# A change to a kernel

A Trainium2 kernel in raw Bass. Each change is traced through the code before it is run; then its result is given, and at the end why.

## The inputs

From the reference program:

~~~python
D_MODEL = 1024
BATCH = 1
SEQ = 256
DEPTH = 2
CHUNK = 64
Q_BLOCK = 128
N_MIXERS = 2
EPS = 1e-6
A_HEADS = 8
A_LAT = 128
IDX_HEADS = 8
IDX_DIM = 64
TOPK_MAX = 256
A_Q_COLS = A_HEADS * A_LAT
A_IN_COLS = A_Q_COLS + A_LAT + IDX_HEADS * IDX_DIM + IDX_DIM + IDX_HEADS
B_HEADS = D_MODEL // 256
B_DK = D_MODEL // B_HEADS
B_DV = 2 * B_DK
B_IN_COLS = 2 * D_MODEL + 2 * (B_HEADS * B_DV)
ROPE_BASE = 10000.0
D_FF = 2816
CONV_W = 3
N_A = (DEPTH + N_MIXERS - 1) // N_MIXERS
N_B = DEPTH // N_MIXERS
DEPTH_2 = 1
D_INNER = 2 * D_MODEL
SSD_HEAD_DIM = 64
SSD_HEADS = D_INNER // SSD_HEAD_DIM
SSD_GROUPS = 4
SSD_HEADS_PER_GROUP = SSD_HEADS // SSD_GROUPS
SSD_STATE = 128
CONV_WIDTH = 4
CHUNK_2 = 128
XBC_WIDTH = D_INNER + 2 * SSD_GROUPS * SSD_STATE
DT_MIN = 0.001
DT_MAX = 0.1
POOL_WINDOWS = (2, 4, 8, 16)
POOL_GROUPS = len(POOL_WINDOWS)
POOL_WIDTH = D_MODEL
POOL_GROUP_WIDTH = POOL_WIDTH // POOL_GROUPS
N_BRANCHES = 2
D_FF_2 = 4 * D_MODEL
N_MOD = 6
NORM_EPS = 1e-5
def setup_inputs(seed=0):
    out = dict(first_inputs(seed))
    for name, value in second_inputs(seed + 1).items():
        if name != "x":
            out[name + "_2"] = value
    return out
def setup_inputs(seed=0):
    import zlib
    import numpy as np
    out = dict(_drawn_inputs(seed))
    spreads = {}
    factors = {'a_q_g': 8.0,
     'a_k_g': 7.49,
     'b_out_g': 5.631,
     'f_conv_b': 4.674,
     'b_ada_2': 3.62,
     'norm_mix_w_2': 2.911,
     'conv_b_2': 36.677,
     'd_skip_2': 156.948,
     'ssd_norm_w_2': 5.224,
     'norm_mlp_w_2': 3.694}
    for name, (base, spread) in spreads.items():
        noise = np.random.default_rng([zlib.crc32(name.encode()), seed]).standard_normal(out[name].shape)
        drawn = base * np.exp(spread * noise) if base else spread * noise
        out[name] = __import__('jax').numpy.asarray(drawn.astype(out[name].dtype))
    for name, factor in factors.items():
        out[name] = (out[name] * factor).astype(out[name].dtype)
    return out
~~~

## The kernel

This version passes the check below. Parts that the changes do not touch are left out, as marked.

~~~python
from contextlib import ExitStack
import numpy as np
import concourse.bass as bass
from concourse import mybir
F32 = mybir.dt.float32
F32R = mybir.dt.float32r
BF16 = mybir.dt.bfloat16
ALU = mybir.AluOpType
ACT = mybir.ActivationFunctionType
AX = mybir.AxisListType
P = 128
SEQ, DM = 256, 1024
NT = DM // P
NB = SEQ // P
# ... lines 15 to 50 left out
_widths = [("ident", P), ("ones", P), ("halves", 2), ("dup", P), ("cos", SEQ), ("sin", SEQ), ("decay", HEADS_B * SEEN),
# ... lines 52 to 56 left out
def val(base, it=None, step=0):
# ... lines 58 to 60 left out
        self.eng, self.sem, self.n, self.it, self.per = eng, sem, 0, None, 0
# ... lines 62 to 66 left out
        self.it, self.per, self.start = it, per, self.n
    def leave(self, turns):
        assert self.n - self.start == self.per, (self.n - self.start, self.per)
        self.n, self.it, self.per = self.start + self.per * turns, None, 0
def build(nc, x, stream, ada, c_rows, params, consts, out):
    ctx = ExitStack()
    with ctx:
# ... lines 74 to 100 left out
        arena = sb("arena", [P, ARENA])
        ps = ctx.enter_context(nc.psum_tensor("ps", [P, 8, 512], F32))
# ... lines 103 to 116 left out
        ident, ones = const("ident", P), const("ones", P)
# ... lines 118 to 140 left out
        def split_hi(act, s, it=None, ds=0):
# ... lines 142 to 145 left out
        def split_lo(dve, s, it=None, ds=0):
# ... lines 147 to 149 left out
        def slab_ready(pe, s, it=None, ds=0):
# ... lines 151 to 155 left out
        def slab_gemm(pe, s, o, hi, lo, it=None, ds=0, first=True, last=True, each=None):
# ... lines 157 to 174 left out
        def both_slab(pe, s, bank, both, it=None, ds=0, first=True, last=True):
# ... lines 176 to 181 left out
        def down_slab(pe, s, hi, lo, first, last, it=None, ds=0):
# ... lines 183 to 250 left out
        def row_root(act, r, sums, at, bank, n, eps, it=None):
            act.wait_ge(sums, at)
            act.activation(row_y, ps[:, bank, 0:SEQ], ACT.Abs_reciprocal_sqrt, bias=eps_cols[eps], scale=1.0 / n).then_inc(root_ready, 1)
        def row_inv(dve, step, r, bank, n, eps, o, done, it=None):
# ... lines 255 to 268 left out
        def vec_inv(dve, step, v, eps):
# ... lines 270 to 272 left out
            step(dve.tensor_scalar(diag[:, 0], ident, inv_tok[:, 0:1], None, ALU.mult))
            dve.tensor_scalar(diag[:, 1], ident, inv_tok[:, 1:2], None, ALU.mult).then_inc(diag_ready, 1)
# ... lines 275 to 292 left out
        def hi_ahead(act, s, it=None, ds=0):
            if s < SLABS:
                split_hi(act, s, it, ds)
        def lo_ahead(dve, s, it=None, ds=0):
# ... lines 297 to 343 left out
        def dot(dve, i, o, it=None, loads=0):
# ... lines 345 to 386 left out
        def attention_pe(pe):
# ... lines 388 to 393 left out
            for m in range(NT):
                if m in (0, 4):
                    pe.wait_ge(x_in if m == 0 else x_in_2, 16)
                for b in range(NB):
                    mm = pe.transpose(x_part(m)[:, b * P:(b + 1) * P], x_tok[:, b, m * P:(m + 1) * P], ident)
# ... lines 399 to 405 left out
            def key_sums(n):
# ... lines 407 to 409 left out
                for b in range(NB):
# ... lines 411 to 413 left out
                    elif n == 1:
                        pe.matmul(ps[:, 6, 2 + b:3 + b], key_squares[0:IDX_DIM, 1, t], ones[0:IDX_DIM, 0:1], start=True, stop=True)
                        mm = pe.matmul(ps[:, 6, 32 + 8 * b:40 + 8 * b], kw_f[64:72, t], con[64:72, CC["ident"] + 64:CC["ident"] + 72],
# ... lines 417 to 457 left out
            for b in range(NB):
                mm = pe.transpose(ps[:, 2, b * P:(b + 1) * P], c_f[:, b * P:(b + 1) * P], ident)
# ... lines 460 to 487 left out
            def turn(h):
# ... lines 489 to 491 left out
                for c in range(3):
                    mm = pe.transpose(ps[:, 6, c * P:(c + 1) * P], prob[:, h % 2, c * P:(c + 1) * P], ident)
# ... lines 494 to 525 left out
        def attention_act(act):
# ... lines 527 to 620 left out
            act.activation(table_probe[:, 2:3], ident[:, 0:1], ACT.Exp).then_inc(act_step, 1)
# ... lines 622 to 642 left out
        def attention_vec(dve, step):
# ... lines 644 to 683 left out
            for i in range(4):
                ins = dve.tensor_scalar(diag[:, i], ident, rs_root[:, i:i + 1], inv_tok[:, i % 2:i % 2 + 1], ALU.mult, ALU.mult)
# ... lines 686 to 835 left out
        def ffn_act(act, L, s0, v, next_gain):
# ... lines 837 to 853 left out
            def pair(p, it=None):
# ... lines 855 to 859 left out
                if p == 0:
                    norm_root(act, v, EPS_A)
                    act.activation(table_probe[:, 5 + L:6 + L], ident[:, 0:1], ACT.Silu).then_inc(act_step, 1)
# ... lines 863 to 965 left out
            for p in range(2 + UNROLL * LATER, FF_PAIRS):
                pair(p)
            add_down(dve, s0 + 3 * FF_PAIRS, v + 1, next_gain, 1 + L)
        def down_sum(dve, end, j, used):
            if j < 3:
                dve.wait_ge(down_done, 3 * end + j + 1)
            else:
                dve.wait_ge(w_used, used)
        def add_down(dve, used, v, g, end):
            for j in range(NT // 2):
                down_sum(dve, end, j, used)
                dve.tensor_tensor(res[:, 2 * j:2 * j + 2].rearrange("p m t -> p (m t)"), res[:, 2 * j:2 * j + 2].rearrange("p m t -> p (m t)"),
                                  ps[:, j, :], ALU.add).then_inc(res_ready, 2)
                if g and j:
                    vec_prep(dve, v, 2 * j - 2, g)
                    vec_prep(dve, v, 2 * j - 1, g)
            if g:
                vec_prep(dve, v, NT - 2, g)
                vec_prep(dve, v, NT - 1, g)
        HEAD = 12
        def per_head(n, per, h, it):
            return val(n + per * h, it, per)
        DOT_AT = (2, 4, 5, 6, 8, 9)
        assert len(DOT_AT) == HEAD_DOTS
        top[0] = 0
        cos_i, sin_i = area(SEQ), area(SEQ)
        q_rot, k_rot = area(2, SEQ), area(2, SEQ)
        v_tok = area(NB, 512)
        g_b = area(4, SEQ)
        decayed = area(SEEN)
        turn_t = area(4, SEQ)
        inv_r = k_rot[:, 0]
        y_n, y_b = q_rot, turn_t
        assert top[0] <= ada_base
        g_taken, ret_taken = sem("g_taken"), sem("ret_taken")
        rot_ready, qk_ready, decayed_ready, v_ready = (sem(n) for n in ("rot_ready", "qk_ready", "decayed_ready", "v_ready"))
        ret_ready, ret_sq, ret_sum, ret_inv = (sem(n) for n in ("ret_ready", "ret_sq", "ret_sum", "ret_inv"))
        g_silu, y_ready, y_hi, y_operand = sem("g_silu"), sem("y_ready"), sem("y_hi"), sem("y_operand")
        def retention_pe(pe):
            def v_slab(s, i, it):
                slab_ready(pe, s, it, HEAD)
                for kk in range(2):
                    k = 2 * i + kk
                    w = slice(kk * 512, (kk + 1) * 512)
                    for b in range(NB):
                        t = slice(b * P, (b + 1) * P)
                        mm = mm3(pe, ps[:, 4 + b, :], a_hi[:, k, t], a_lo[:, k, t], w_hi[:, s % RING, w], w_lo[:, s % RING, w],
                                 k == 0, k == NT - 1)
                mm.then_inc(w_used, 1)
            def scores(h, it):
                pe.wait_ge(rot_ready, per_head(2, 2, h, it))
                for b in range(NB):
                    for d in range(2):
                        mm = pe.matmul(ps[:, 7, b * SEQ:b * SEQ + SEQ - b * P], k_rot[:, d, b * P:(b + 1) * P], q_rot[:, d, b * P:SEQ],
                                       start=(d == 0), stop=(d == 1))
                mm.then_inc(qk_ready, 1)
            def weigh(h, it):
                pe.wait_ge(decayed_ready, per_head(1, 1, h, it))
                pe.wait_ge(v_ready, per_head(2, 2, h, it))
                for e in range(4):
                    o = ps[:, 4 + e // 2, (e % 2) * SEQ:(e % 2 + 1) * SEQ]
                    c = slice(e * P, (e + 1) * P)
                    pe.matmul(o[:, 0:P], v_tok[:, 0, c], decayed[:, 0:P], start=True, stop=True)
                    pe.matmul(o[:, P:SEQ], v_tok[:, 0, c], decayed[:, P:SEQ], start=True, stop=False)
                    pe.matmul(o[:, P:SEQ], v_tok[:, 1, c], decayed[:, SEQ:SEEN], start=False, stop=True).then_inc(ret_ready, 1)
            def sums(h, it):
                pe.wait_ge(sq_added, per_head(ADDED_RET + 2, 2, h, it))
                pe.matmul(ps[:, 7, 0:SEQ], ones, sq[:, 0], start=True, stop=True).then_inc(ret_sum, 1)
# ... lines 1034 to 1041 stand in the diff
                        v_slab(own, j - 4, it)
                    elif h == 0 and j == 0:
                        two_slabs(pe, own, [ps[:, i, 0:SEQ] for i in range(2)], a_hi, a_lo, ready(a_ready, 2 * NT)(pe))
                    elif h or j > 1:
                        slab_gemm(pe, own, ps[:, j % 4, 0:SEQ], a_hi, a_lo, it, HEAD)
                    if h == 0 and j == 2:
                        sum_added(pe, 2)
                    if h == 0 and j == 3:
                        spread_inv(pe, 2)
                    if j == 6:
                        scores(h, it)
                    if j == 8:
                        weigh(h, it)
                    if j == 10:
                        sums(h, it)
            head(0)
            with pe.Fori(0, HEADS_B - 1) as it:
                head(1, it)
            def tile_of(n):
                def each(k):
                    pe.wait_ge(y_operand, n + k + 1)
                return each
            out_pe(pe, S_BOUT, True, b_hi, b_lo, res_ready, 3 * NT, (tile_of(0), tile_of(NT)))
        def retention_act(act):
            def head(h, it=None):
                def silu(n):
                    act.wait_ge(g_taken, per_head(2 + n, 4, h, it))
                    act.activation(g_b[:, n], g_b[:, n], ACT.Silu).then_inc(g_silu, 1)
                for j in range(12):
                    s = S_B + HEAD * h + j
                    split_hi(act, s + 4, it, HEAD)
                    if h == 0 and j == 2:
                        act_inv(act, 2)
                    if j == 7:
                        act.wait_ge(w_used, val(s + 1, it, HEAD))
                        for b in range(NB):
                            act.activation(v_tok[:, b], ps[:, 4 + b, :], ACT.Copy, scale=inv_tok[:, b:b + 1]).then_inc(v_ready, 1)
                    if j == 9:
                        for i in range(2):
                            act.wait_ge(ret_ready, per_head(2 * i + 2, 4, h, it))
                            act.activation(sq[:, 2 * i:2 * i + 2].rearrange("p m t -> p (m t)"), ps[:, 4 + i, :], ACT.Square).then_inc(ret_sq, 1)
                    if j == 11:
                        row_root(act, RS_RET + h, ret_sum, per_head(1, 1, h, it), 7, 512, EPS_A, it)
                for n in range(4):
                    silu(n)
                for e in range(4):
                    act.wait_ge(y_ready, per_head(e + 1, 4, h, it))
                    o = slice(e, e + 1) if it is None else bass.ds(it * 4 + 4 * h + e, 1)
                    act.activation(b_hi[:, o].rearrange("p a t -> p (a t)"), y_b[:, e], ACT.Copy).then_inc(y_hi, 1)
            head(0)
            with act.Fori(0, HEADS_B - 1) as it:
                head(1, it)
            out_act(act, S_BOUT, 2, 3, "ffn_g1")
        def retention_vec(dve, step):
            add_pairs(dve, 2)
            def tables():
                vec_inv(dve, step, 2, EPS_A)
                split_lo(dve, S_B + 5)
                dve.wait_ge(inv_ready, 2)
                dve.wait_ge(tables_in, 32)
                dve.tensor_tensor(cos_i, const("cos", SEQ), inv[:, :], ALU.mult).then_inc(g_taken, 1)
                dve.tensor_tensor(sin_i, const("sin", SEQ), inv[:, :], ALU.mult).then_inc(ret_taken, 1)
                dve.wait_ge(ret_taken, 1)
            def head(h, it=None):
                def rotary(o, bank, used):
                    dve.wait_ge(w_used, val(used, it, HEAD))
                    for n, (x_h, table) in enumerate([(0, cos_i), (1, sin_i), (0, sin_i), (1, cos_i)]):
# ... lines 1109 to 1112 left out
                for j in range(12):
# ... lines 1114 to 1123 left out
                    if j == 3:
                        dve.wait_ge(rot_ready, per_head(1, 2, h, it))
                        rotary(k_rot, 2, s + 1)
                    if j == 7:
                        dve.wait_ge(qk_ready, per_head(1, 1, h, it))
                        dve.tensor_tensor(decayed, ps[:, 7, 0:SEEN], const("decay", SEEN) if it is None else con[:, bass.ds(it * SEEN + CC["decay"] + SEEN * h, SEEN)],
                                          ALU.mult).then_inc(decayed_ready, 1)
                    if j == 10:
                        dve.wait_ge(ret_sq, per_head(2, 2, h, it))
# ... lines 1133 to 1135 left out
                    if j >= 8:
                        dve.wait_ge(w_used, val(s + 1, it, HEAD))
                        dve.tensor_tensor(g_b[:, j - 8], ps[:, j - 8, 0:SEQ], inv[:, :], ALU.mult).then_inc(g_taken, 1)
                dve.wait_ge(ret_inv, per_head(1, 1, h, it))
                def y_lo(e):
                    dve.wait_ge(y_hi, per_head(e + 1, 4, h, it))
# ... lines 1142 to 1147 left out
                for e in range(4):
# ... lines 1149 to 1151 left out
                    dve.wait_ge(ret_taken, per_head(2 + e, 4, h, it))
                    dve.wait_ge(g_silu, per_head(e + 1, 4, h, it))
# ... lines 1154 to 1157 left out
                dve.wait_ge(y_operand, per_head(4, 4, h, it))
# ... lines 1159 to 1209 left out
        cv = area(6, SEQ)
# ... lines 1211 to 1229 left out
        gates = area(2 * NT, SEQ)
        top[0] = 0
        merged = area(2, SEQ)
        part, low_part = area(2, 2, SEQ), area(2, 2, SEQ)
        assert top[0] <= tail
        win = [cv[:, 0:2], cv[:, 2:4]]
        dt_x_ready, dt_e_ready, decay_a, dt_ready = sem("dt_x_ready"), sem("dt_e_ready"), sem("decay_a"), sem("dt_ready")
        tap_done, conv_done, act_done, z_done, u_done = (sem(n) for n in ("tap_done", "conv_done", "act_done", "z_done", "u_done"))
        cb_ready, cb_masked, own_ready, own_copied = sem("cb_ready"), sem("cb_masked"), sem("own_ready"), sem("own_copied")
        x_turned, x_tok_ready = sem("x_turned"), sem("x_tok_ready")
        rows_stored, rows_landed, first_gaps, gap_ready, exp_done, seen_ready, y_done = (
            sem(n) for n in ("rows_stored", "rows_landed", "first_gaps", "gap_ready", "exp_done", "seen_ready", "y_done"))
        yz_ready, ysq_ready, ysum_ready, inv_s_ready = (sem(n) for n in ("yz_ready", "ysq_ready", "ysum_ready", "inv_s_ready"))
        z_silu, yn_ready, yhi_ready, yssd_ready = sem("z_silu"), sem("yn_ready"), sem("yhi_ready"), sem("yssd_ready")
        gate_ready, pooled_ready, pooled_hi, pooled_operand = (sem(n) for n in ("gate_ready", "pooled_ready", "pooled_hi", "pooled_operand"))
        pw_ready, pw_hi, pw_operand = sem("pw_ready"), sem("pw_hi"), sem("pw_operand")
        parts_ready, merged_ready, merged_hi, merged_operand = (sem(n) for n in ("parts_ready", "merged_ready", "merged_hi", "merged_operand"))
        low_parts, parts_gated = sem("low_parts"), sem("parts_gated")
        POOL_AT = (1, 4, 6, 9)
        def gate_at(m):
            return S_GATE + m + (2 if m >= GATES_FIRST else 0)
        def in_group(n, per, g, it):
            return val(n + per * g, it, per)
        def ssd_pe(pe):
            for k in range(NT):
                sum_squares(pe, 4, k)
            two_slabs(pe, S_DT, [ps[:, 4, 0:SEQ], ps[:, 0, 0:SEQ]], a_hi, a_lo, ready(a_ready, 4 * NT)(pe))
            def slab(j, g, it):
                if j < 2 and g:
                    pe.wait_ge(z_done, in_group(j + 3, 4, g - 1, it))
                elif 2 <= j < 4 and g:
                    pe.wait_ge(u_done, in_group(j - 1, 2, g - 1, it))
                elif 4 <= j < 10:
                    pe.wait_ge(conv_done, in_group(j - 3, 6, g, it))
                elif j >= 10:
                    pe.wait_ge(z_done, in_group(j - 9, 4, g, it))
                slab_gemm(pe, S_GRP + GRP * g + j, ps[:, j % 4, 0:SEQ], a_hi, a_lo, it, GRP)
            def tail_sums(g, it):
                pe.wait_ge(sq_added, in_group(ADDED_SSD + 2, 2, g, it))
                pe.matmul(ps[:, 5, 0:SEQ], ones, sq[:, 0], start=True, stop=True).then_inc(ysum_ready, 1)
            def group(g, it=None):
                def products():
                    if g:
                        pe.wait_ge(yz_ready, in_group(1, 1, g - 1, it))
                    else:
                        pe.wait_ge(dt_x_ready, 1)
                    pe.wait_ge(act_done, in_group(2, 6, g, it))
                    for b in range(NB):
                        mm = pe.matmul(ps[:, 4, b * SEQ:b * SEQ + SEQ - b * P], cv[:, 0, b * P:(b + 1) * P], cv[:, 1, b * P:SEQ],
                                       start=True, stop=True)
                    mm.then_inc(cb_ready, 1)
                def turn_steps():
                    pe.wait_ge(dt_x_ready, 1)
                    for b in range(NB):
                        mm = pe.matmul(ps[:, 5, SSD_HEADS * b:SSD_HEADS * (b + 1)], dt_x[0:SSD_HEADS, b * P:(b + 1) * P],
                                       con[0:SSD_HEADS, CC["ident"]:CC["ident"] + SSD_HEADS], start=True, stop=True)
                    mm.then_inc(own_ready, 1)
                def running():
                    pe.wait_ge(dt_x_ready, 3)
                    pe.matmul(ps[0:SSD_HEADS, 5, SEQ:2 * SEQ], dt_tok[:, 0], steps, start=True, stop=False)
                    pe.matmul(ps[0:SSD_HEADS, 5, SEQ + P:2 * SEQ], dt_tok[:, 1], steps[:, 0:P], start=False, stop=True).then_inc(own_ready, 1)
                def own():
                    pe.wait_ge(dt_ready, 1)
                    for b in range(NB):
                        pe.matmul(ps[:, 5, SSD_HEADS * (2 + b):SSD_HEADS * (3 + b)], cum[0:SSD_HEADS, b * P:(b + 1) * P],
                                  con[0:SSD_HEADS, CC["ident"]:CC["ident"] + SSD_HEADS], start=True, stop=True)
                    for k in range(2):
# ... lines 1297 to 1311 stand in the diff
                        pe.wait_ge(x_tok_ready, in_group(2, 2, g, it))
                    if q == 2:
                        pe.wait_ge(cb_masked, in_group(1, 1, g, it))
                    pair = (2 * q, 2 * q + 1)
                    o = [ps[SSD_P * i:SSD_P * (i + 1), 7 if q < 2 else 4, (q % 2) * SEQ:(q % 2 + 1) * SEQ] for i in range(2)]
                    for i, j in enumerate(pair):
                        pe.matmul(o[i], x_tok2[:, 0, j * SSD_P:(j + 1) * SSD_P], seen[j % 4][:, 0:SEQ], start=True, stop=False)
                    for i, j in enumerate(pair):
                        pe.matmul(o[i][:, P:SEQ], x_tok2[:, 1, j * SSD_P:(j + 1) * SSD_P], seen[j % 4][:, SEQ:SEEN],
                                  start=False, stop=True).then_inc(y_done, 1)
                for j in range(GRP):
                    if j or g:
                        slab(j, g, it)
                    if j == 2 and g:
                        tail_sums(g - 1, it)
                    if j == 4:
                        products()
                    if j == 0 and not g:
                        turn_steps()
                    if j == 3 and not g:
                        running()
                    if j == 4 and not g:
# ... lines 1334 to 1341 stand in the diff
            def pools():
                pe.wait_ge(pooled_operand, GROUPS)
                pe.wait_ge(yssd_ready, GROUPS)
                for a in range(2):
                    s = S_POOL + a
                    slab_ready(pe, s)
                    for n in range(4):
                        for k in range(2):
                            t = slice((2 * n + k) * P, (2 * n + k + 1) * P)
                            i = 4 * a + 2 * (n // 2) + k
                            mm = mm3(pe, ps[:, 4 + 2 * a + n // 2, (n % 2) * SEQ:(n % 2 + 1) * SEQ], w_hi[:, s % RING, t], w_lo[:, s % RING, t],
                                     c_hi[:, i], c_lo[:, i], k == 0, k == 1)
                    mm.then_inc(w_used, 1)
            for m in range(2 * NT):
                if m == GATES_FIRST:
                    pools()
                if m < 2:
                    pe.wait_ge(z_done, 4 * GROUPS)
                elif m < 4:
                    pe.wait_ge(u_done, 2 * GROUPS)
                else:
                    pe.wait_ge(gate_ready, m - 3)
                slab_gemm(pe, gate_at(m), ps[:, m % 4, 0:SEQ], a_hi, a_lo)
                if m == 2:
                    tail_sums(GROUPS - 1, None)
            pe.wait_ge(gate_ready, 2 * NT)
            pe.wait_ge(pw_operand, NT)
            pe.sem_inc(parts_ready, 2)
            def merge_tile(m, it=None):
                pe.wait_ge(parts_ready, val(m + 1, it, 2))
                s, bank = S_MERGE + 3 * m, 2 * (m % 2)
                if m < NT - 1:
                    both_slab(pe, s, bank, b_both, it, 6, last=False)
                    both_slab(pe, s + 1, bank, b_both[:, NT:2 * NT], it, 6, first=False)
                    both_slab(pe, s + 2, bank + 1, c_both[:, :, :, 0:SEQ], it, 6)
                else:
                    slab_gemm(pe, s, ps[:, bank, 0:SEQ], b_hi, b_lo, last=False)
                    slab_gemm(pe, s + 1, ps[:, bank, 0:SEQ], b_hi[:, NT:2 * NT], b_lo[:, NT:2 * NT], first=False)
                    slab_gemm(pe, s + 2, ps[:, bank + 1, 0:SEQ], c_hi, c_lo)
            with pe.Fori(0, NT // 2 - 1) as it:
                for m in range(2):
                    merge_tile(m, it)
            for m in range(NT - 2, NT):
                merge_tile(m)
            out_pe(pe, S_WOUT, False, a_hi, a_lo, res_ready, 5 * NT, (ready(merged_operand, 0)(pe),))
        def ssd_act(act):
            mod_act(act)
            act.activation(c_hi_wide[:, :, SEQ:SEQ + 2], mlp_shift, ACT.Copy).then_inc(shift_hi, 1)
            hi_ahead(act, S_DT + 4)
            act.activation(neg_a[0:SSD_HEADS, :], pcol("a_log", 0, SSD_HEADS), ACT.Exp).then_inc(decay_a, 1)
            def tail(j, g, it):
                if j == 1:
                    act.wait_ge(yz_ready, in_group(1, 1, g, it))
                    act.activation(sq[:, 0:4], z_s, ACT.Square).then_inc(ysq_ready, 1)
                if j == 3:
                    row_root(act, RS_SSD + g, ysum_ready, in_group(1, 1, g, it), 5, 512, EPS_B, it)
                if j == 6:
                    act.wait_ge(yn_ready, in_group(1, 1, g, it))
                    o = slice(4 * g, 4 * g + 4) if it is None else bass.ds(it * 4 + 4 * g, 4)
                    act.activation(b_hi[:, o], y_f, ACT.Copy).then_inc(yhi_ready, 1)
            def group(g, it=None):
                def prm(t, j):
                    c = COL["grp"] + 38 * g + 5 * t + j
                    return par[:, c:c + 1] if it is None else par[:, bass.ds(it * 38 + c, 1)]
                def used(j):
                    act.wait_ge(w_used, val(S_GRP + GRP * g + j + 1, it, GRP))
                def silu(j):
                    act.wait_ge(conv_done, in_group(j + 1, 6, g, it))
                    act.activation(cv[:, j], cv[:, j], ACT.Silu).then_inc(act_done, 1)
                def gaps(k):
                    for b in range(NB):
                        c = slice(0, SEQ) if b == 0 else slice(SEQ, SEEN)
                        h = GROUP_HEADS * g + k
                        h = slice(h, h + 1) if it is None else bass.ds(it * GROUP_HEADS + h, 1)
                        row = cum_all[:, k, b * P:SEQ] if g else ps[:, 7, k * SEQ + b * P:(k + 1) * SEQ]
                        act.activation(seen[k % 4][:, c], row, ACT.Relu, bias=cum_tok[:, b, h], scale=-1.0).then_inc(first_gaps, 1)
                def exps(k):
                    if k < 2:
                        act.wait_ge(first_gaps, in_group(2 * k + 2, 4, g, it))
                    else:
                        act.wait_ge(gap_ready, in_group(2 * k - 2, 12, g, it))
                    act.activation(seen[k % 4], seen[k % 4], ACT.Exp, scale=-1.0 if k < 2 else 1.0).then_inc(exp_done, 1)
                def first_distances():
                    if g:
                        act.wait_ge(rows_landed, in_group(16, 16, g, it))
                    else:
                        act.wait_ge(own_copied, 1)
                    gaps(0)
                    gaps(1)
                def decays(k):
                    exps(k)
                    exps(k + 1)
                def gate_silu():
                    act.wait_ge(z_done, in_group(4, 4, g, it))
                    act.activation(z_s, z_s, ACT.Silu).then_inc(z_silu, 1)
                for j in range(GRP):
                    if g and j != 6:
                        tail(j, g - 1, it)
                    split_hi(act, S_GRP + GRP * g + j + 4, it, GRP)
                    if j == 6:
# ... lines 1442 to 1450 stand in the diff
                    used(j)
                    if j < 6:
                        act.activation(cv[:, j], ps[:, j % 4, 0:SEQ], ACT.Identity, bias=prm(j, 4), scale=prm(j, 3)).then_inc(tap_done, 1)
                        if j == 0 and not g:
                            act.wait_ge(dt_x_ready, 2)
                            act.activation(dt_e, dt_e, ACT.Exp, scale=-1.0).then_inc(dt_e_ready, 1)
                    elif j < 10:
                        act.activation(z_s[:, j - 6], ps[:, j % 4, 0:SEQ], ACT.Copy).then_inc(z_done, 1)
                    else:
                        o = u_f[:, 2 * g + j - 10] if it is None else u_f[:, bass.ds(it * 2 + 2 * g + j - 10, 1)].rearrange("p a t -> p (a t)")
                        act.activation(o, ps[:, j % 4, 0:SEQ], ACT.Copy).then_inc(u_done, 1)
                    if 1 <= j < 6:
                        silu(j - 1)
            group(0)
            with act.Fori(0, GROUPS - 1) as it:
                group(1, it)
            def pools():
                for a in range(2):
                    hi_ahead(act, S_POOL + a + 4)
                    act.wait_ge(w_used, S_POOL + a + 1)
                    for n in range(4):
                        act.activation(sq[:, 4 * a + n], ps[:, 4 + 2 * a + n // 2, (n % 2) * SEQ:(n % 2 + 1) * SEQ], ACT.Copy,
                                       scale=pcol("pool_scale", 4 * a + n)).then_inc(pw_ready, 1)
                    act.wait_ge(pw_ready, 4 * a + 4)
                    act.activation(c_hi[:, 4 * a:4 * a + 4], sq[:, 4 * a:4 * a + 4], ACT.Copy).then_inc(pw_hi, 1)
            for m in range(2 * NT):
                if m == GATES_FIRST:
                    pools()
                tail(m, GROUPS - 1, None)
                hi_ahead(act, gate_at(m) + 4)
                act.wait_ge(w_used, gate_at(m) + 1)
                if m == NT:
                    act.wait_ge(yssd_ready, GROUPS)
                act.activation(gates[:, (m + NT) % (2 * NT)], ps[:, m % 4, 0:SEQ], ACT.Sigmoid).then_inc(gate_ready, 1)
                if m - 1 in POOL_AT:
                    g = POOL_AT.index(m - 1)
                    act.wait_ge(pooled_ready, g + 1)
                    act.activation(c_hi[:, 2 * g:2 * g + 2], win_of(g), ACT.Copy).then_inc(pooled_hi, 1)
            def merge_tile(m, it=None):
                for n in range(3):
                    split_hi(act, S_MERGE + 3 * m + n + 4, it, 6)
                if m < NT - 1:
                    act.wait_ge(w_used, val(S_MERGE + 3 * m + 3, it, 6))
                    for n in range(2):
                        ins = act.activation(low_part[:, m % 2, n], ps[:, 2 * (m % 2) + n, SEQ:2 * SEQ], ACT.Copy)
                    ins.then_inc(low_parts, 1)
                act.wait_ge(merged_ready, val(m + 1, it, 2))
                o = a_hi[:, m] if it is None else a_hi[:, bass.ds(it * 2 + m, 1)].rearrange("p a t -> p (a t)")
                act.activation(o, merged[:, m % 2], ACT.Copy).then_inc(merged_hi, 1)
            with act.Fori(0, NT // 2 - 1) as it:
                for m in range(2):
                    merge_tile(m, it)
            for m in range(NT - 2, NT):
                merge_tile(m)
            load_root_table(act, 5)
            for m in range(NT):
                hi_ahead(act, S_WOUT + m + 4)
                act.wait_ge(res_ready, NT * 5 + m + 1)
                act.activation(c_hi[:, m], res[:, m], ACT.Copy, scale=eff_scale[:, 1, m:m + 1]).then_inc(a_hi_ready, 1)
                square(act, 5, m)
        def win_of(g):
            return win[g % 2]
        def ssd_vec(dve, step):
            dve.tensor_scalar(steps, const("tri", SEQ), -1.0, None, ALU.is_gt)
            dve.tensor_copy(head_row[0:SSD_HEADS], con[0:SSD_HEADS, CC["ident"]:CC["ident"] + 2].unsqueeze(2).broadcast_to((SSD_HEADS, 2, P)))
            mod_vec(dve, step)
            dve.wait_ge(shift_hi, 1)
# ... lines 1518 to 1545 left out
                return par[:, c:c + 1] if it is None else par[:, bass.ds(it * 38 + c, 1)]
            def skip(t, g, it):
                dve.wait_ge(y_done, in_group(4 * (t // 2) + 4, 8, g, it))
                step(dve.scalar_tensor_tensor(out=cv[:, 2 + t], in0=cv[:, 2 + t], scalar=prm(30 + t, g, it),
                                              in1=ps[:, 4 if t // 2 else 7, (t % 2) * SEQ:(t % 2 + 1) * SEQ], op0=ALU.mult, op1=ALU.add))
            def tail(j, g, it):
                if j == 0:
                    skip(2, g, it)
                    skip(3, g, it)
                    dve.wait_ge(z_silu, in_group(1, 1, g, it))
                    dve.tensor_tensor(z_s, cv[:, 2:6], z_s, ALU.mult).then_inc(yz_ready, 1)
                if j == 1:
                    dve.wait_ge(ysq_ready, in_group(1, 1, g, it))
                    add_four(dve, ADDED_SSD + 2 * g, 2, it)
                if j == 3:
                    row_inv(dve, step, RS_SSD + g, 5, 512, EPS_B, inv_s, inv_s_ready, it)
                if j == 6:
                    dve.wait_ge(inv_s_ready, in_group(1, 1, g, it))
                    for t in range(4):
                        ins = dve.scalar_tensor_tensor(out=y_f[:, t], in0=z_s[:, t], scalar=prm(34 + t, g, it), in1=inv_s,
                                                       op0=ALU.mult, op1=ALU.mult)
                    ins.then_inc(yn_ready, 1)
                if j == 7:
                    dve.wait_ge(yhi_ready, in_group(1, 1, g, it))
                    o = slice(4 * g, 4 * g + 4) if it is None else bass.ds(it * 4 + 4 * g, 4)
                    dve.tensor_tensor(b_lo[:, o], y_f, b_hi[:, o].bitcast(F32), ALU.subtract).then_inc(yssd_ready, 1)
            def group(g, it=None):
                def heads_of(c, n=1):
                    return slice(c, c + n) if it is None else bass.ds(it * GROUP_HEADS + GROUP_HEADS * g + c, n)
                def gaps(k):
                    if k == 2:
                        dve.wait_ge(rows_landed, in_group(16, 16, g, it))
                    if k == 2 and g:
                        dve.wait_ge(yssd_ready, in_group(1, 1, g - 1, it))
                    if k >= 4:
                        dve.wait_ge(y_done, in_group(k - 3, 8, g, it))
                    for b in range(NB):
                        c = slice(0, SEQ) if b == 0 else slice(SEQ, SEEN)
                        dve.tensor_scalar(seen[k % 4][:, c], cum_all[:, k, b * P:SEQ], cum_tok[:, b, heads_of(k)], 0.0,
                                          ALU.subtract, ALU.min).then_inc(gap_ready, 1)
                def weighted(k0):
                    for k in (k0, k0 + 1):
                        dve.wait_ge(exp_done, in_group(k + 1, 8, g, it))
                        dve.tensor_tensor(seen[k % 4], seen[k % 4], cb, ALU.mult).then_inc(seen_ready, 1)
                for j in range(GRP):
                    if g and j != 7:
                        tail(j, g - 1, it)
                    if j < 7 and not (g and j == 1):
                        split_lo(dve, S_GRP + GRP * g + j + (4 if g and j == 0 else 3), it, GRP)
                    if not g and j == 0:
                        steps_by_token()
                    if j < 6:
                        dve.wait_ge(tap_done, in_group(j + 1, 6, g, it))
                        for n in range(1, 4):
                            ins = dve.scalar_tensor_tensor(out=cv[:, j, n:SEQ], in0=ps[:, j % 4, 0:SEQ - n], scalar=prm(5 * j + 3 - n, g, it),
                                                           in1=cv[:, j, n:SEQ], op0=ALU.mult, op1=ALU.add)
                            if n < 3:
                                step(ins)
                        ins.then_inc(conv_done, 1)
                    if not g and j in (0, 2):
                        {0: softplus, 2: rows}[j]()
                    if j == 5:
                        dve.wait_ge(cb_ready, in_group(1, 1, g, it))
                        dve.scalar_tensor_tensor(out=cb, in0=const("tri", SEEN), scalar=-1.0, in1=ps[:, 4, 0:SEEN],
                                                 op0=ALU.is_gt, op1=ALU.mult).then_inc(cb_masked, 1)
                    if j == 4 and not g:
                        dve.wait_ge(own_ready, 3)
                        dve.tensor_copy(cum_tok.rearrange("p b h -> p (b h)"), ps[:, 5, 64:128]).then_inc(own_copied, 1)
                        dve.wait_ge(own_copied, 1)
                    if j == 7:
                        if not g:
                            dve.wait_ge(cb_masked, 1)
                        for b in range(NB):
                            dve.wait_ge(x_turned, in_group(b + 1, 2, g, it))
# ... lines 1620 to 1625 stand in the diff
                        weighted(2 * (j - 8))
                    if j in (9, 10):
                        gaps(2 * (j - 7))
                        gaps(2 * (j - 7) + 1)
# ... lines 1630 to 1636 stand in the diff
                        skip(0, g, it)
                        skip(1, g, it)
                        split_lo(dve, S_GRP + GRP * g + j + 4, it, GRP)
            group(0)
            with dve.Fori(0, GROUPS - 1) as it:
                step.enter(it, 18)
                group(1, it)
            step.leave(GROUPS - 1)
            dve.wait_ge(u_done, 2 * GROUPS)
            step(dve.memset(sq[:, NT - 1], 1.0))
            def pool(g):
                u = u_f[:, 2 * g:2 * g + 2]
                cur = u
                if g == GROUPS - 1:
                    w = 2 ** (g + 1)
                    cur, running = win[g % 2], win[(g + 1) % 2]
                    for t in range(2):
                        ins = dve.tensor_tensor_scan(running[:, t], sq[:, NT - 1], u[:, t], 0.0, ALU.mult, ALU.add)
                    step(ins)
                    dve.tensor_copy(cur[:, :, 0:w], running[:, :, 0:w])
                    step(dve.tensor_tensor(cur[:, :, w:SEQ], running[:, :, w:SEQ], running[:, :, 0:SEQ - w], ALU.subtract))
                else:
                    for i in range(g + 1):
                        nxt = win[i % 2]
                        dve.tensor_copy(nxt[:, :, 0:2 ** i], cur[:, :, 0:2 ** i])
                        step(dve.tensor_tensor(nxt[:, :, 2 ** i:SEQ], cur[:, :, 2 ** i:SEQ], cur[:, :, 0:SEQ - 2 ** i], ALU.add))
                        cur = nxt
                for t in range(2):
                    ins = dve.tensor_tensor(cur[:, t, 0:16], cur[:, t, 0:16], const("ramp", 16, at=16 * g), ALU.mult)
                step(ins)
                dve.scalar_tensor_tensor(out=cur, in0=cur, scalar=0.5 ** (g + 1), in1=u, op0=ALU.mult, op1=ALU.subtract).then_inc(pooled_ready, 1)
                dve.wait_ge(pooled_ready, g + 1)
            def pooled_lo(g):
                dve.wait_ge(pooled_hi, g + 1)
                dve.tensor_tensor(c_lo[:, 2 * g:2 * g + 2], win_of(g), c_hi[:, 2 * g:2 * g + 2].bitcast(F32), ALU.subtract).then_inc(pooled_operand, 1)
                dve.wait_ge(pooled_operand, g + 1)
            def pools():
                for a in range(2):
                    lo_ahead(dve, S_POOL + a + 3)
                    dve.wait_ge(pw_hi, a + 1)
                    dve.tensor_tensor(c_lo[:, 4 * a:4 * a + 4], sq[:, 4 * a:4 * a + 4], c_hi[:, 4 * a:4 * a + 4].bitcast(F32),
                                      ALU.subtract).then_inc(pw_operand, 4)
            for m in range(2 * NT):
                if m == GATES_FIRST:
                    pools()
                tail(m, GROUPS - 1, None)
                if m:
                    lo_ahead(dve, gate_at(m) + 3)
                if m in POOL_AT:
                    pool(POOL_AT.index(m))
                if m - 1 in POOL_AT:
                    pooled_lo(POOL_AT.index(m - 1))
            def merge_tile(m, it=None):
                for n in range(3):
                    split_lo(dve, S_MERGE + 3 * m + n + 3, it, 6)
                u = m % 2
                tile_gates = [gates[:, i] if it is None else gates[:, bass.ds(it * 2 + i, 1)].rearrange("p a t -> p (a t)") for i in (NT + m, m)]
                if m < NT - 1:
                    dve.wait_ge(low_parts, val(m + 1, it, 2))
                    for n in range(2):
                        ins = dve.tensor_tensor(part[:, u, n], ps[:, 2 * u + n, 0:SEQ], low_part[:, u, n], ALU.add)
                    ins.then_inc(parts_ready, 1)
                    dve.wait_ge(parts_ready, val(m + 3, it, 2))
                    for n in range(2):
                        ins = dve.tensor_tensor(part[:, u, n], part[:, u, n], tile_gates[n], ALU.mult)
                else:
                    dve.wait_ge(w_used, S_MERGE + 3 * m + 3)
# ... lines 1704 to 1752 left out
        def mlp_pe(pe):
# ... lines 1754 to 1770 left out
            def turn_res(r):
                b, half = r // 2, r % 2
                for m in range(4):
                    mm = pe.transpose(ps[:, r, m * P:(m + 1) * P], res[:, 4 * half + m, b * P:(b + 1) * P], ident)
# ... lines 1775 to 2084 left out
def _consts():
# ... lines 2086 to 2089 left out
    put("ident", np.eye(P))
# ... lines 2091 to 2126 left out
~~~

## The check

Each version is built for the chip and then run in the instruction-level simulator with its race detector on. The run must end, and the outputs must be finite and agree with the reference within bounds. A version can fail by a data race, a semaphore race, a deadlock, NaN or inf, wrong values, a read of memory that it has not written, or a refusal by the build. The simulator fills memory that was never written with NaN and refuses most reads of bytes that still belong to an earlier tile.

## Change 1, to the kernel above

~~~diff
--- before.py
+++ after.py
@@ -1034,8 +1034,8 @@
             def head(h, it=None):
                 for j in range(12):
                     own = S_B + HEAD * h + j
-                    if j == 0 and h:
-                        pe.wait_ge(g_taken, per_head(1, 4, h, it))
+                    if j < 4 and h:
+                        pe.wait_ge(g_taken, per_head(j - 2, 4, h, it))
                     if j == 4 and h:
                         pe.wait_ge(ret_taken, per_head(1, 4, h, it))
                     if 4 <= j < 8:
@@ -1297,15 +1297,17 @@
                         mm = pe.matmul(ps[:, 7, k * SEQ:(k + 1) * SEQ], head_row[0:SSD_HEADS, k], cum[0:SSD_HEADS, :], start=True, stop=True)
                     mm.then_inc(own_ready, 1)
                 def turn():
-                    pe.wait_ge(act_done, in_group(6, 6, g, it))
+                    pe.wait_ge(act_done, in_group(5, 6, g, it))
                     if g:
                         pe.wait_ge(inv_s_ready, in_group(1, 1, g - 1, it))
                     else:
                         pe.wait_ge(own_copied, 1)
+                    for t in range(3):
+                        for b in range(NB):
+                            pe.transpose(ps[:, 5 + b, t * P:(t + 1) * P], cv[:, 2 + t, b * P:(b + 1) * P], ident)
+                    pe.wait_ge(act_done, in_group(6, 6, g, it))
                     for b in range(NB):
-                        for t in range(4):
-                            mm = pe.transpose(ps[:, 5 + b, t * P:(t + 1) * P], cv[:, 2 + t, b * P:(b + 1) * P], ident)
-                        mm.then_inc(x_turned, 1)
+                        pe.transpose(ps[:, 5 + b, 3 * P:4 * P], cv[:, 5, b * P:(b + 1) * P], ident).then_inc(x_turned, 1)
                 def head_pair(q):
                     pe.wait_ge(seen_ready, in_group(2 * q + 2, 8, g, it))
                     if q == 0:
@@ -1334,8 +1336,11 @@
                         own()
                     if j == 6:
                         turn()
-                    if j >= 8:
+                    if j in (8, 9):
                         head_pair(j - 8)
+                    if j == 11:
+                        head_pair(2)
+                        head_pair(3)
             group(0)
             with pe.Fori(0, GROUPS - 1) as it:
                 group(1, it)
@@ -1442,9 +1447,10 @@
                         silu(5)
                     if j == 6:
                         first_distances()
+                        decays(0)
                         if g:
                             tail(j, g - 1, it)
-                    if 7 <= j < 11:
+                    if 8 <= j < 11:
                         decays(2 * (j - 7))
                     if j == 10:
                         gate_silu()
@@ -1620,6 +1626,7 @@
                             dve.tensor_tensor(x_tok2[:, b].rearrange("p (h d) -> p h d", h=GROUP_HEADS),
                                               ps[:, 5 + b, :].rearrange("p (h d) -> p h d", h=GROUP_HEADS),
                                               dt_tok[:, b, heads_of(0, GROUP_HEADS)].unsqueeze(2).broadcast_to((P, GROUP_HEADS, SSD_P)), ALU.mult).then_inc(x_tok_ready, 1)
+                        weighted(0)
                     if g and j == 7:
                         tail(j, g - 1, it)
                     if j > 8:
@@ -1630,7 +1637,6 @@
                     if j >= 7:
                         split_lo(dve, S_GRP + GRP * g + j + 3, it, GRP)
                     if j == 7:
-                        weighted(0)
                         gaps(2)
                         gaps(3)
                     if j == 11:
~~~

### Trace

1. The diff, hunk by hunk.
 - Hunk 1: retention PE, `head`. One wait at j 0 becomes a wait at each of j 0..3 on `g_taken`; touches PSUM banks 0..3.
 - Hunk 2: SSD PE, `turn`. Transposes of `cv[:, 2..4]` are issued after `act_done` 5, that of `cv[:, 5]` after 6; banks 5 and 6, `x_turned`.
 - Hunk 3: PE `group`. Head pairs 2 and 3 both run at j 11; bank 4, `seen`, `y_done`.
 - Hunk 4: ACT `group`. `decays(0)` moves from j 7 to j 6, ahead of `tail(6)`; `seen[0..1]`, `exp_done`.
 - Hunks 5 and 6: DVE `group`. At j 7, `weighted(0)` moves ahead of `tail(7, g - 1)` and of the slab split; reads `cb`, writes `seen[0..1]`, increments `seen_ready`.

2. Hunk 1: does each wait name the right reader? `tables` increments `g_taken` once, then each head four times at j 8..11 with `ps[:, j - 8, 0:SEQ]`. After head h-1 the count is 4h+1, and the read of bank b is complete at 4(h-1)+1+b+1 = 4h-2+b. The new wait `per_head(j - 2, 4, h, it)` is 4h-2+j. For h=1 the values are 2, 3, 4, 5; for h=2, 6..9; for h=3, 10..13. Slab j writes bank j%4 = j, so each bank is released by its own reader. All increments come from DVE, so no different increments can meet one wait. Banks 4 and 5 keep the `ret_taken` wait at j 4. This hunk closes.

3. Hunk 2: is `act_done` 5 enough for three tiles? ACT runs `silu(j - 1)` at j 1..5, so silu 0..4 give counts 1..5, and `silu(5)` at j 6 gives 6. Tiles `cv[:, 2]`, `cv[:, 3]`, `cv[:, 4]` are finished at 3, 4, 5. The fourth, `cv[:, 5]`, is read after the second wait. Bank 5 is still guarded by `inv_s_ready` of group g-1, or by `own_copied` in group 0. The reader of bank 6, the previous group's `x_tok2` product, was seen by PE through `x_tok_ready` before the previous head pairs.

4. Is `x_turned` still a sound signal? The increment for b=0 is on the last transpose into bank 5, and the first six transposes precede it. The Trainium skill states that matmuls on TensorE start and complete in program order, so count 1 covers all of bank 5 and count 2 all of bank 6. DVE reading bank 5 while PE writes bank 6 uses different banks. It closes.

5. Hunk 3: can delaying pairs 2 and 3 block DVE? `gaps(4)`..`gaps(7)` wait for `y_done` 1..4, all from pairs 0 and 1 at PE j 8 and 9. Pair 2 needs `weighted(4)` at DVE j 10, pair 3 needs `weighted(6)` at DVE j 11. The first `skip` calls at DVE j 11 wait for `y_done` 4 only, and `skip(2)`, `skip(3)` wait for 8 in the next group. Slab 11 needs `split_lo` of offset 11, made at DVE j 8, and `z_done` 2, made by ACT at j 7. No cycle. Reuse of `seen[0]` by ACT in the next group follows `used(6)`, and PE's slab 6 comes after its pairs. It closes.

6. Hunk 4: does `decays(0)` at ACT j 6 have its inputs? `exps(0)` waits `first_gaps` 2 and `exps(1)` waits 4, both incremented by `first_distances` just before. Later `decays` run at j 8, 9, 10 with k 2, 4, 6, as formerly. Its position matters, however: for g>=1 it now precedes ACT's `tail(6, g - 1)`, which holds `act.wait_ge(yn_ready, ...)`.

7. Hunk 5: who writes what `weighted(0)` reads? It executes `dve.tensor_tensor(seen[k % 4], seen[k % 4], cb, ALU.mult)`. `seen[0..1]` is covered by `exp_done`. `cb` is written by DVE at j 5, `dve.scalar_tensor_tensor(out=cb, ...).then_inc(cb_masked, 1)`. Is the write ordered before the read?
 For group 0: `if not g: dve.wait_ge(cb_masked, 1)` stands at the head of j 7. Closed.
 For g>=1 that wait does not exist, so another chain must carry it.

8. The chain in the old version for g=1: cb at j 5, then DVE `tail(6)` issues y_f with `then_inc(yn_ready, 1)`; ACT `tail(6)` waits `yn_ready`, then increments `yhi_ready`; DVE `tail(7)` waits `yhi_ready`, and only then came `weighted(0)`. That wait observed a DVE instruction later than cb. In the new version `weighted(0)` precedes `tail(7)`, so this wait is not yet met.

9. Is there a replacement chain in group 1 (trip 0; trips 1 and 2 are alike)? Every wait DVE passes between cb and `weighted(0)`:
 - `inv_s_ready` in `tail(6)`: its increment belongs to `row_inv` at j 3, before cb.
 - `split_lo` at j 5 is before cb in the loop body; the one at j 6 consumes the ACT split for offset 9, made at ACT j 5. Its body is left out, but its source precedes `silu(5)`.
 - `x_turned` 1 and 2: PE had waited `act_done` 6, hence `conv_done` 6. At DVE j 5 the `ins.then_inc(conv_done, 1)` is issued before the cb instruction, so it does not cover cb. PE's slab 6 used the split made at DVE j 3. PE's `cb_masked` wait is only in `head_pair` with q 2, much later.
 - `exp_done` 1 and 2: ACT had waited `conv_done` 6, `used(6)`, `rows_landed` and `first_gaps`. With `decays(0)` moved ahead of `tail(6)`, `yn_ready` is not among them. Had it stayed at j 7, `exp_done` would have carried cb's completion.
 The issuer of the row loads is left out, but `rows_landed` for group g serves `cum_all`, and nothing printed ties it to this group's cb.

10. Does same-queue order suffice? The Trainium skill's VectorE page warns that DRAIN does not make a same-engine read-after-write safe and that AWS's compiler treats such a dependency as needing a semaphore. It also says one intervening DVE op removed the measured stale read; here y_f, a split and two `x_tok2` products intervene, so silicon values would likely be right. The race detector concerns ordering, though: the explicit `cb_masked` wait in group 0 stands across intervening splits too, and exists just where the yhi chain is missing. The finding is an unordered write and read of `cb` on DVE in groups 1..3.

11. Remaining place: `x_tok_ready` feeds pair 0 unchanged. `gaps(2)` for g>=1 still has its `yssd_ready` wait, after `tail(7)`. The `step` total of 18 per trip is unaffected, since no `step` call moved.

12. Weighing: hunks 1 to 3 close, and no cycle appears. Moving both `decays(0)` and `weighted(0)` ahead of the yn/yhi handshake removes the only ordering of `cb` for g>=1, on every schedule. The forecast is a data race on `cb`, reported in group 1, unless the detector accepts DVE queue order.

Verdict before the run: it fails with a data race (chance of passing: 13 in 100).

### Result

The version failed with a data race.

~~~text
RaceCondition: Single-core race (core 0)
READ(arena) without proper synchronization with prior op WRITE(arena) which is DVE instruction #1206, but this READ is only synchronized with DVE instructions through #1205.
Prior Instruction I-10844 : DVE TensorScalarPtr wait:S[cb_ready]>=R[DVE_tmp_10841] out=[dt.float32@arena_set+7680:[[9180, 128], [1, 384]]] in=[dt.float32@con_set+2818:[[3266, 128], [1, 384]], -1, dt.float32@ps_set+2048:[[4096, 128], [1, 384]]] op0=AluOpType.is_gt reverse0=False op1=AluOpType.mult reverse1=False apply_transpose=False is_tensor_scalar_addr=False is_scalar_tensor_tensor=True is_tensor_tensor_scan=False negate_second_output=False  update:S[cb_masked]++1
Current Instruction I-10901 : DVE TensorTensor wait:S[exp_done]>=R[DVE_tmp_10898] out=[dt.float32@arena_set+6912:[[9180, 128], [1, 384]]] in=[dt.float32@arena_set+6912:[[9180, 128], [1, 384]], dt.float32@arena_set+7680:[[9180, 128], [1, 384]]] op=AluOpType.mult  update:S[seen_ready]++1
~~~

## Trying a fix

Steps 7 to 9 found it: DVE write #1206 (I-10844, `cb`, arena 7680) increments `cb_masked`, but `weighted(0)`, I-10901, reads those 384 columns synchronized only through #1205. In groups 1..3 it needs the `cb_masked` wait that j 7 has only for group 0.

~~~diff
--- before.py
+++ after.py
@@ -1620,6 +1620,5 @@
                         dve.wait_ge(own_copied, 1)
                     if j == 7:
-                        if not g:
-                            dve.wait_ge(cb_masked, 1)
+                        dve.wait_ge(cb_masked, in_group(1, 1, g, it))
                         for b in range(NB):
                             dve.wait_ge(x_turned, in_group(b + 1, 2, g, it))
~~~

`in_group(1, 1, g, it)` gives 1 to 4 for the four groups, exactly the count after each group's one increment. The next increment follows this wait on DVE, so no semaphore race or cycle arises. The wait covers `weighted(0)` and every later read of `cb` in the group, and adds no `step` call. The remaining risk is a second fault in groups 1..3 that the first one hid, though the printed chains for `seen`, `x_tok2` and the banks close. Chance of passing: 90 in 100.

The patched version passed the check.

The passing run confirms the missing `cb_masked` wait in the looped groups; the patched version was not run on a chip. The patch cures the fault and keeps all six hunks. It gives up only that the two `x_tok2` products, which do not read `cb`, may start before `cb` is complete; a wait just before `weighted(0)` would spare them. No hunk was tested alone.

## Why change 1 failed

The deciding rule comes from the message: between a DVE write and a later DVE read of the same bytes the checker wants a wait that covers the write, or an explicit drain, even on one queue. Before the change, DVE `tail(7)` waited `yhi_ready`, and ACT reached `decays(0)` only after `tail(6)` had waited `yn_ready`; either one covered `cb`. The change moved `weighted(0)` ahead of the first and `decays(0)` ahead of the second, so neither was left.

The Trainium skill says DRAIN alone does not make a same-engine read safe, but that one intervening DVE op removed the measured stale read. Four `y_f` operations, a split and two `x_tok2` products stand between here, so likely only the checker objects; no chip run was made.

The trace in hindsight. The forecast was right. Steps 7 to 9 decided it. One detail in steps 5 and 9 is false: in ACT's loop `used(j)` stands after the `if j == 6:` block, so `first_distances` and `decays(0)` run before `used(6)`, and the last such wait ahead of them is `used(5)`. PE's slab 5 also comes after the previous group's pairs, and no `used` wait reaches `cb`, so both conclusions stand.

The recounted `g_taken` values (2 to 5, 6 to 9, 10 to 13), the `y_done` counts and the split offsets hold. Step 9 rested partly on left-out lines, among them the bodies of `split_lo` and `row_inv`, and the issuer behind `rows_landed`. The message settles that none of them covered `cb`. It also settles the doubt in steps 10 and 12: the detector does not accept DVE queue order. The pass of the patched version supports the conclusions of steps 2 to 6, which name no second fault.

To carry over. When a read is moved ahead of a handshake with another engine, list every wait or explicit drain that still stands before it and check that at least one of them proves that the earlier write on the same engine has completed. Follow each such wait to the place of its increment in the new version, since the same change may have moved that too. Do this separately for the first group and for the loop.
